# A change to a kernel

A Trainium2 kernel in Tile. Each change is traced through the code before it is run; then its result is given, and at the end why.

## The inputs

From the reference program:

~~~python
D_MODEL = 2048
BATCH = 1
SEQ = 256
DEPTH = 2
DEC_BATCH = 8
DEC_SEQ = 4
PAST_LEN = 2048
PAGE_SIZE = 128
S5_WIDTH = D_MODEL // 2
CONV_WIDTH = D_MODEL - S5_WIDTH
S5_GROUP_CH = 16
S5_GROUPS = S5_WIDTH // S5_GROUP_CH
S5_STATE = 64
IN_COLS = S5_WIDTH + 2 * CONV_WIDTH
CONV_K = 31
D_FF = (11 * D_MODEL) // 4
FFN_K = 3
PE_DIM = 256
LN_EPS = 1e-5
DT_MIN = 1e-3
DT_MAX = 1e-1
ALPHA = (2.0 * DEPTH) ** 0.25
BETA = (8.0 * DEPTH) ** -0.25
kernel_name = "hymba_s5_conformer_convffn_deepnorm_step"
~~~

The reference program's inputs, by name, type and shape:

~~~text
x_prompt: float32 [1, 256, 2048]
x_sample: float32 [8, 4, 2048]
state_s5_re: float32 [2, 8, 64, 64]
state_s5_im: float32 [2, 8, 64, 64]
cache_conv: float32 [2, 8, 30, 1024]
cache_ffn_conv: float32 [2, 8, 2, 11264]
p_prompt: float32 [2, 1, 256, 256]
p_sample: float32 [2, 8, 4, 256]
w_in: float32 [2, 2048, 3072]
s5_lam_re: float32 [2, 64, 64]
s5_lam_im: float32 [2, 64, 64]
s5_log_dt: float32 [2, 64]
s5_b_re: float32 [2, 64, 64, 16]
s5_b_im: float32 [2, 64, 64, 16]
s5_c_re: float32 [2, 64, 16, 64]
s5_c_im: float32 [2, 64, 16, 64]
s5_d: float32 [2, 64, 16]
s5_w_glu: float32 [2, 1024, 1024]
conv_w: float32 [2, 31, 1024]
conv_b: float32 [2, 1024]
conv_ln_g: float32 [2, 1024]
conv_ln_b: float32 [2, 1024]
w_out: float32 [2, 2048, 2048]
ln1_g: float32 [2, 2048]
ln1_b: float32 [2, 2048]
ffn_w_up: float32 [2, 2048, 11264]
ffn_conv_w: float32 [2, 3, 11264]
ffn_conv_b: float32 [2, 11264]
ffn_w_down: float32 [2, 5632, 2048]
ln2_g: float32 [2, 2048]
ln2_b: float32 [2, 2048]
pe_w: float32 [2, 256, 2048]
pe_w_gate: float32 [2, 2048, 2048]
ln3_g: float32 [2, 2048]
ln3_b: float32 [2, 2048]
~~~

## The kernel

This version passes the check below. Parts that the changes do not touch are left out, as marked.

~~~python
from contextlib import ExitStack
import concourse.bass as bass
import concourse.tile as tile
from concourse import mybir
from concourse.masks import make_identity
F32 = mybir.dt.float32
F32R = mybir.dt.float32r
I32 = mybir.dt.int32
AF = mybir.ActivationFunctionType
OP = mybir.AluOpType
P = 128
DM = 2048
KD = DM // P
SEQ = 256
NB = 8
NT = 4
TOK = SEQ + NB * NT
DEPTH = 2
GROUPS = 64
ST = 64
CIN = 16
NPAIR = GROUPS // 2
S5C = 8
CVC = 8
CK = 31
FF = 44
FH = (15, 15, 14)
# ... lines 28 to 32 left out
CBW = CW + NB * CS
STW = CBW - 3
EW = 2 + SEQ + NB * 6
TG = TOK // 3
STEP = 4
NCH = TOK // STEP
UB = 8
SB = 8
SPLIT_AHEAD = 2
RAW_BUFS = 4
SUB_BUFS = 5
LO_BUFS = 4
RATE = (1.05, 0.9)
SETUP_RATE = 3
BANK = 1400.0
TICK = 2
U_LAG = 8000.0
BACK_LAG = 7000.0
LOAD_LAG = 8000.0
PS_LAG = 1500.0
PJ_LAG = 6000.0
Q_LAG = 3000.0
W1 = 8
MEAN = 4
B_LAG = 6000.0
M0_LAG = 8000.0
# ... lines 59 to 64 stand in the diff
NATIVE = 10
G_CUT = (32, 40, 64, 64)
U_AT = {1: [4], 2: [5], 3: [6], 4: [7]}
PRM = {}
_o = 0
for _n, _w in (("ln1_g", 16), ("ln1_b", 16), ("ln2_g", 16), ("ln2_b", 16),
               ("conv_b", 8), ("conv_ln_g", 8), ("conv_ln_b", 8), ("s5_d", 8),
               ("ffn_conv_w0", 88), ("ffn_conv_w1", 88), ("ffn_conv_w2", 88), ("ffn_conv_b", 88)):
    PRM[_n] = _o
    _o += _w
NPRM = _o
NMIX = PRM["ffn_conv_w0"]
EPARTS = ((0, 1), (2, 3, 4, 5), (6, 7), (8, 9), (10, 11, 12, 13), (14, 15))
def _order(mat, ms, ks, g):
    ms, ks = list(ms), list(ks)
    out = [(mat, k, m) for k in ks for m in ms[:g]]
    for m in ms[g:]:
        out += [(mat, k, m) for k in ks]
    return out
def layer_phases():
    ph = [("u0", _order("w_in", range(4), range(KD), 4))]
    for j in range(CVC):
        ph.append((f"p{j}", _order("w_in", [8 + j, 16 + j], range(KD), 0)))
        if j in U_AT:
            ph.append((f"v{j}", _order("w_in", U_AT[j], range(KD), 0)))
    ph.append(("g", _order("s5_w_glu", range(8), range(8), 4)))
    ph.append(("o", _order("w_out", range(KD), range(KD), 5)))
    for z, ms in enumerate(EPARTS[:3]):
        ph.append((f"e{z}", _order("pe_w", ms, range(PEK), 0)))
    j0 = 0
    for h, n in enumerate(FH):
        ms = [m for j in range(j0, j0 + n) for m in (j, FF + j)]
        ph.append((f"up{h}", _order("ffn_w_up", ms, range(KD), 5 if h == 0 else 0)))
# ... lines 98 to 101 left out
        ph.append((f"dn{h}", dn))
        j0 += n
    for z, ms in enumerate(EPARTS[3:]):
        ph.append((f"e{3 + z}", _order("pe_w", ms, range(PEK), 0)))
    ph.append(("pg", _order("pe_w_gate", range(KD), range(KD), 5)))
    return ph
PHASES = layer_phases()
NBLK = sum(len(b) for _, b in PHASES)
NUNIT = NBLK // UB
# ... lines 111 to 130 left out
class Core:
    def __init__(self, tc, a, ctx):
# ... lines 133 to 142 left out
        self.pos = 0
# ... lines 144 to 150 left out
    def stream_dma(self, upto):
        upto = min(upto, self.nblk // UB - 1)
        while self.next_dma <= upto:
            u = self.next_dma
            t = self.wp.tile([P, UB * P], F32, tag="wraw", name="wraw", bufs=RAW_BUFS)
            self.nc.sync.dma_start(t, self.a["wts"][u])
            self.raw[u] = t
            self.next_dma += 1
    def stream_hi(self, upto):
        upto = min(upto, self.nblk // SB - 1)
        while self.next_hi <= upto:
            s = self.next_hi
            if s < NATIVE:
                self.stream_dma(s)
                self.sub[s] = [self.raw.pop(s)]
# ... lines 166 to 169 left out
            hi = self.wp.tile([P, SB * P], F32R, tag="whi", name="whi", bufs=SUB_BUFS)
            self.nc.scalar.activation(hi, self.raw[s], AF.Copy)
            self.sub[s] = [hi]
            self.next_hi += 1
    def stream_lo(self, upto):
        upto = min(upto, self.nblk // SB - 1)
        while self.next_lo <= upto:
# ... lines 177 to 181 left out
            lo = self.wp.tile([P, SB * P], F32R, tag="wlo", name="wlo", bufs=LO_BUFS)
            self.V.tensor_tensor(lo, self.raw.pop(s), self.sub[s][0].bitcast(F32), OP.subtract)
            self.sub[s].append(lo)
            self.next_lo += 1
            self.freed.append((s + RAW_BUFS, self.dve_c + FREE_LAG))
    def next_block(self):
        s, o = divmod(self.pos, SB)
        if o == 0:
# ... lines 190 to 193 left out
            self.sub.pop(s - 1, None)
# ... lines 195 to 198 left out
        self.pos += 1
        return [w[:, o * P:(o + 1) * P] for w in self.sub[s]]
    def start(self, gen, rate):
        b = [gen, rate, 0.0]
        self.bg.append(b)
        return b
    def defer(self, n, fn):
        self.late.append([n, fn])
    def at(self, ns, fn):
        self.timed.append((self.pe_t + ns, fn))
# ... lines 209 to 213 left out
    def flush(self):
        while self.late:
            self.late.pop(0)[1]()
    def tick(self):
        for x in self.late:
            x[0] -= 1
        while self.late and self.late[0][0] <= 0:
            self.late.pop(0)[1]()
        while self.freed and self.freed[0][1] <= self.pe_t:
            self.stream_dma(self.freed.pop(0)[0])
# ... lines 224 to 266 left out
    def pipeline(self, n, stages):
        last = max(d for d, _ in stages)
        for t in range(n + last):
            for d, f in stages:
                if 0 <= t - d < n:
                    f(t - d)
            if t >= last:
                yield
    def lazy(self, gen):
        self.lz, self.lz_n = gen, 0
    def need(self, k):
        while self.lz is not None and self.lz_n <= k + LOOK:
            try:
                next(self.lz)
                self.lz_n += 1
            except StopIteration:
                self.lz = None
    def acc_tile(self):
        while self.evq and self.evq[0][0] <= self.acc_n - 5:
            self.evict()
        self.acc_n += 1
        return self.ps.tile([P, 512], F32, tag="acc", name="acc", bufs=5)
    def evict(self):
        self.evq.pop(0)[1]()
        self.ev_pos = self.pos
    def sums(self, blocks):
        tot = {}
        for _, k, m in blocks:
            tot[m] = tot.get(m, 0) + 1
        return tot, {m: 0 for m in tot}, {}
# ... lines 297 to 306 stand in the diff
            if m not in accs:
                if wide and len(accs) == 4:
                    accs[m] = (1 << 30, self.ps.tile([P, 512], F32, tag="one", name="acc5", bufs=1))
                else:
                    t = self.acc_tile()
                    accs[m] = (self.acc_n, t)
            out = accs[m][1][:, :TOK]
            n = seen[m]
            first, last = n == 0, n == tot[m] - 1
            if len(w) == 1:
                self.pe_t += 485.0
                nc.tensor.matmul(out, w[0], self.x32[k], start=first, stop=last)
            else:
# ... lines 320 to 328 stand in the diff
            seen[m] += 1
            if last:
                a, t = accs.pop(m)
                self.evq.append((a, lambda m=m, t=t: evac(m, t[:, :TOK])))
            if self.evq and self.pos - self.ev_pos >= EV_GAP:
                self.evict()
        while self.evq:
            self.evict()
    def strips(self, out, w, x, start, stop):
        for b in range(4):
            c = slice(32 * b, 32 * b + 32)
            self.nc.tensor.matmul(out[c], w[:, c], x, start=start, stop=stop, tile_position=(0, 32 * b))
    def ln_begin(self, n):
        return {"n": n, "i": 0}
    def ln_tile(self, tag, bufs=1):
        return self.lp.tile([P, TOK], F32, tag=tag, name=tag, bufs=bufs)
# ... lines 345 to 352 stand in the diff
        st["i"] += 1
        if i == 0:
            def mean():
                cps = self.ln_banks(st, 1)[0]
                nc.tensor.matmul(cps[:, :TOK], self.ones_d, v, start=True, stop=True)
                st["c"], st["s1"], st["s2"] = self.ln_tile("ln_c"), self.ln_tile("ln_s1"), self.ln_tile("ln_s2")
                nc.scalar.activation(st["c"], cps[:, :TOK], AF.Copy, scale=float(DM) / P)
                st["v0"] = v
            def first():
                self.V.tensor_tensor(v, v, st["c"], OP.subtract)
                nc.scalar.activation(st["s2"], v, AF.Square)
            self.defer(st.get("mean", 2) if st["n"] == DM else MEAN, mean)
            self.defer(2, first)
            return
        def shift():
            if not (last and st.get("pre")):
                self.V.tensor_tensor(v, v, st["c"], OP.subtract)
            st["q"] = self.ln_tile("ln_q", 1)
            nc.scalar.activation(st["q"], v, AF.Square)
        def add():
            if last:
                st["tail"] = (v, st["q"])
                return
            self.V.tensor_tensor(st["s1"], st["v0"] if i == 1 else st["s1"], v, OP.add)
            self.V.tensor_tensor(st["s2"], st["s2"], st["q"], OP.add)
        self.defer(1, shift)
        self.defer(2, add)
    def ln_pre(self, st, v, scale=1.0):
        def pre():
            st["pre"] = True
            self.V.scalar_tensor_tensor(v, v, scale, st["c"], op0=OP.mult, op1=OP.subtract)
        self.defer(3, pre)
    def ln_finish(self, st, fill=None, keep=False, subs=()):
        nc = self.nc
        ahead = fill and st["n"] == DM
        fill = fill or (lambda i: None)
        V = self.V
        full, col = self.ones_d, self.ones_d[:, 0:1]
        mul = float(DM) / st["n"]
        self.flush()
        b0, b1 = self.ln_banks(st, 2)
        tail = st["tail"]
        st["md"], st["r"] = b1[:, :TOK], b0[:, 8:8 + TOK]
        def stats(k, i, v):
            for z in range(3):
                nc.tensor.matmul(b0[:TG, 3 * i + z:3 * i + z + 1], v[:, TG * z:TG * z + TG], col,
                                 start=(k + i + z == 0), stop=(k + i + z == 4))
        stats(0, 0, st["s1"])
        stats(0, 1, st["s2"])
        nc.tensor.matmul(b1[:, :TOK], full, st["s1"], start=True, stop=False)
        fill(0)
        if ahead:
            self.stream_lo(self.pos // SB + SPLIT_AHEAD + 1)
        stats(1, 0, tail[0])
        nc.tensor.matmul(b1[:, :TOK], full, tail[0], start=False, stop=True)
        stats(1, 1, tail[1])
        q, t, w = [self.lp.tile([TG, 3], F32, tag=f"ln_n{k}", name=f"ln_n{k}", bufs=1) for k in range(3)]
        e = self.lp.tile([TG, 6], F32, tag="ln_ne", name="ln_ne", bufs=1)
        yi = self.lp.tile([TG, 3], I32, tag="ln_ni", name="ln_ni", bufs=1)
        if keep:
            t1 = self.ln_tile("ln_s1")
            nc.scalar.activation(t1, st["md"], AF.Copy, scale=mul)
            st["md"] = t1
        V.tensor_scalar(e, b0[:TG, 0:6], mul, None, op0=OP.mult)
        V.tensor_tensor(q, e[:, 0:3], e[:, 0:3], OP.mult)
        V.scalar_tensor_tensor(q, e[:, 3:6], EPS, q, op0=OP.add, op1=OP.subtract)
        V.tensor_scalar(yi, q.bitcast(I32), 1, None, op0=OP.logical_shift_right)
        V.tensor_scalar(yi, yi, -1.0, 1597463007.0, op0=OP.mult, op1=OP.add)
        y = yi.bitcast(F32)
        V.tensor_tensor(t, y, y, OP.mult)
        V.tensor_tensor(t, t, q, OP.mult)
        V.tensor_scalar(w, t, 0.375, -1.25, op0=OP.mult, op1=OP.add)
        V.tensor_tensor(t, t, w, OP.mult)
        V.scalar_tensor_tensor(w, t, 1.875, y, op0=OP.add, op1=OP.mult)
        V.tensor_tensor(t, w, w, OP.mult)
        V.scalar_tensor_tensor(t, t, 0.5, q, op0=OP.mult, op1=OP.mult)
        V.scalar_tensor_tensor(w, t, 1.5, w, op0=OP.subtract, op1=OP.mult)
        y = w
        dg = self.ln_tile("ln_q")[:TG].rearrange("p (z t) -> p z t", z=3)
# ... lines 432 to 440 stand in the diff
            t2 = self.ln_tile("ln_s2")
            nc.scalar.activation(t2, st["r"], AF.Copy)
            st["r"] = t2
    def ln_sub(self, st, v):
        nc = self.nc
        self.V.tensor_tensor(v, v, st["md"], OP.subtract)
    def ln_scale(self, st, v):
        t = self.ln_tile("ln_d", 2)
        self.V.tensor_tensor(t, v, st["r"], OP.mult)
        return t
    def split_hi(self, k, src, scale=1.0):
        self.nc.scalar.activation(self.xh[k], src, AF.Copy, scale=scale)
    def split_lo(self, k, src, scale=1.0):
        if scale == 1.0:
            self.V.tensor_tensor(self.xl[k], src, self.xh[k].bitcast(F32), OP.subtract)
        else:
            self.V.scalar_tensor_tensor(self.xl[k], src, scale, self.xh[k].bitcast(F32),
                                                op0=OP.mult, op1=OP.subtract)
    def split_x(self, k, src, scale=1.0):
        self.split_hi(k, src, scale)
        self.split_lo(k, src, scale)
    def xs(self, k):
        self.need(k)
        return self.xh[k], self.xl[k]
    def prm(self, name, i):
        if name in ("ln3_g", "ln3_b"):
# ... lines 467 to 471 left out
    def ln_layer(self, st, which, fill=None):
        nc = self.nc
        early = 3
        self.ln_finish(st, fill, subs=[lambda m=m: self.ln_sub(st, self.x32[m]) for m in range(early)])
        gb = [(self.prm(f"ln{which}_g", m), self.prm(f"ln{which}_b", m)) for m in range(KD)]
        def norm(m):
            t = self.ln_scale(st, self.x32[m])
            g, b = gb[m]
            nc.scalar.activation(self.xh[m], t, AF.Identity, bias=b, scale=g)
            nc.scalar.activation(self.x32[m], t, AF.Identity, bias=b, scale=g)
        def low(m):
            self.V.tensor_tensor(self.xl[m], self.x32[m], self.xh[m].bitcast(F32), OP.subtract)
        norm(0)
        if fill:
            fill(2)
        self.lazy(self.pipeline(KD, ((2, lambda m: m and norm(m)), (3, low),
                                     (0, lambda m: m < early or self.ln_sub(st, self.x32[m])))))
        self.need(-LOOK)
    def setup(self, mp):
# ... lines 491 to 493 left out
        room = [(self.stack_tile(mp).rearrange("p s w -> p (s w)"), 4 * STW // C)]
        room += [(self.sm[n].rearrange("p q i m -> p (q i m)"), k) for n, k in (("e", 16), ("o", 13))]
        used = [0]
        def tl(w=C):
            k = -(-w // C)
            while used[0] + k > room[0][1]:
                room.pop(0)
# ... lines 501 to 519 left out
        w = [tl() for _ in range(5)]
# ... lines 521 to 527 left out
        thl, t1, t2, f = tl(), tl(), tl(), tl()
        thr = mp.tile([P, C], F32R, tag="yw", name="thr", bufs=1)
# ... lines 530 to 532 left out
        V.tensor_scalar(t1, thh, C1, None, op0=OP.mult)
        V.tensor_scalar(t2, t1, MG, -MG, op0=OP.add, op1=OP.add)
        V.tensor_tensor(t1, t1, t2, OP.subtract)
# ... lines 536 to 538 left out
        V.tensor_tensor(f, t1, t2, OP.add)
# ... lines 540 to 542 left out
        V.tensor_scalar(t1, f, 4294967296.0, None, op0=OP.mult)
        V.tensor_copy(self.fint, t1)
        sn, sh, cm, cs = tl(), tl(), tl(), tl()
        yield None
        nc.scalar.activation(sn, f, AF.Sin, scale=6.283185307179586)
        nc.scalar.activation(sh, f, AF.Sin, scale=3.141592653589793)
# ... lines 549 to 557 left out
        V.tensor_tensor(t1, li, li, OP.mult)
        V.tensor_tensor(den, den, t1, OP.add)
# ... lines 560 to 572 left out
        V.tensor_tensor(t1, a1i, li, OP.mult)
        V.tensor_tensor(qr, qr, t1, OP.add)
        V.tensor_tensor(qr, qr, den, OP.mult)
        V.tensor_tensor(qi, a1i, lr, OP.mult)
        V.tensor_tensor(t1, nr, li, OP.mult)
        V.tensor_tensor(qi, qi, t1, OP.subtract)
# ... lines 579 to 582 left out
        u1 = [tl(3 * C).rearrange("p (k c) -> p k c", k=3) for _ in range(2)]
        qs = [tl(4 * C).rearrange("p (k c) -> p k c", k=4) for _ in range(2)]
        def cmul(o, x, y, n):
            w = [u[:, :n] for u in u1]
            y = [v.rearrange("p (k c) -> p k c", k=1).to_broadcast([P, n, C]) for v in y]
# ... lines 588 to 599 left out
        for _ in range(W1):
            yield None
        tp = self.ps.tile([P, 512], F32, tag="one", name="tp", bufs=1)
# ... lines 603 to 616 left out
    def wait(self, ns):
        t = self.pe_t + ns
        for _ in range(40):
# ... lines 620 to 626 left out
    def stack_tile(self, mp, j=0):
        if j % 2:
            return self.big_tile().bitcast(F32).rearrange("p (s w) -> p s w", s=4)
        return mp.tile([P, 4, STW], F32, tag="stack", name="stack", bufs=1)
# ... lines 631 to 648 left out
    def s5_into(self, m, bt, qb):
        V = self.V
        shp = [P, 4, 2, ST]
        V.tensor_tensor(m, qb, bt[:, :, 0:1].to_broadcast(shp), OP.mult)
        V.tensor_tensor(qb, qb, bt[:, :, 1:2].to_broadcast(shp), OP.mult)
# ... lines 654 to 657 left out
    def s5_out(self, l, c, cc, bc, pw, bs, work):
        nc, V = self.nc, self.V
        sl = slice(l * NPAIR + 4 * c, l * NPAIR + 4 * c + 4)
        shp = [P, 4, 4, 2 * CIN]
        m1, m2 = work(shp), work(shp)
        cb = cc.rearrange("p q i o -> p q (i o)").rearrange("p q (k w) -> p q k w", k=1).to_broadcast(shp)
        ap = [self.aP[:, i, :, sl].rearrange("p k q -> p q k").rearrange("p q (k o) -> p q k o", o=1)
              .to_broadcast(shp) for i in range(2)]
# ... lines 666 to 671 left out
        nc.scalar.activation(pw[:, :, 0, 0], cc[:, :, 0], AF.Copy)
        nc.scalar.activation(pw[:, :, 1, 0], cc[:, :, 1], AF.Copy, scale=-1.0)
        yield 1.0
        shp = [P, 4, 2 * CIN]
        s1, s2 = work(shp), work(shp)
        bb = bc.rearrange("p q i o -> p q (i o)")
        qq = [self.q[:, i, sl].rearrange("p (q o) -> p q o", o=1).to_broadcast(shp) for i in range(2)]
# ... lines 679 to 685 left out
    def s5_steps(self, bs, pw, kp):
        nc = self.nc
        kps = self.ps.tile([P, 512], F32, tag="one", name="kps", bufs=1)
# ... lines 689 to 695 left out
        for g in range(2):
            nc.scalar.activation(kp[:, 3:7, g], kv, AF.Copy, scale=self.mask2[:, g:g + 1])
    def s5_early(self, l, pool):
        nc, V, eng = self.nc, self.V, self.nc.sync
        def once(n, shp):
            return pool.tile(shp, F32, name=n, tag=n, bufs=1)
# ... lines 702 to 707 left out
        def work(shp):
            n = 1
            for d in shp[1:]:
                n *= d
            t = pool.tile([P, 512], F32, tag="sw", name="sw", bufs=3)[:, :n]
            if len(shp) == 3:
                return t.rearrange("p (a b) -> p a b", b=shp[2])
            return t.rearrange("p (a b c) -> p a b c", b=shp[2], c=shp[3])
        for c in range(S5C):
# ... lines 717 to 722 left out
            ed, od, kd = [self.dp.tile(shp, F32, tag=f"{n}_d{c}", name=f"{n}_d{c}", bufs=1) for n, shp in (
# ... lines 724 to 732 left out
            k0 = kp[:, 3].rearrange("p g o -> p (g o)")
            V.scalar_tensor_tensor(k0, self.eye, sd[:, c:c + 1], k0, op0=OP.mult, op1=OP.add)
# ... lines 735 to 738 left out
    def s5(self, l, mp):
# ... lines 740 to 742 left out
        def once(n, shp):
            return mp.tile(shp, F32, name=n, tag=n, bufs=1)
# ... lines 745 to 760 left out
        def work(shp):
            while finals:
                finals.pop(0)()
            n = 1
            for d in shp[1:]:
                n *= d
            t = mp.tile([P, 2 * N4], F32, tag="sw", name="sw", bufs=4)[:, :n]
            if len(shp) == 3:
                return t.rearrange("p (a b) -> p a b", b=shp[2])
            return t.rearrange("p (a b c) -> p a b c", b=shp[2], c=shp[3])
        def initial():
            hw = mp.tile([P, NPAIR, NB], F32, name="hw", tag="yw")
            shp = [P, NPAIR, NB]
            sl = slice(l * NPAIR, (l + 1) * NPAIR)
            ar, ai = [self.aP[:, i, 3, sl].rearrange("p (c o) -> p c o", o=1).to_broadcast(shp) for i in range(2)]
# ... lines 776 to 782 left out
        def load_e(c, eng, bt=None):
            if early:
                e = mp.tile([P, 4, 2, ST], F32, name="sbt", tag="sbt", bufs=1)
                eng.dma_start(e, early[c][0])
                return (e,)
            bt = bt or self.s5_load(l, c, mp, eng, "b")
            return bt, self.s5_load(l, c, mp, eng, "q")
# ... lines 790 to 794 left out
        def load_o(c, eng):
            if early:
                o = mp.tile([P, 4, 2, 4, CIN], F32, name="sqb", tag="sqb", bufs=1)
# ... lines 798 to 800 left out
            return self.s5_load(l, c, mp, eng, "o")
        def load_u(c):
            us = mp.tile([P, 4, NCH], F32, name="ust", tag="ust", bufs=2)
# ... lines 804 to 807 left out
        def make_e(c, bt, qb=None):
# ... lines 809 to 814 left out
            for g in range(2):
                nc.scalar.activation(ef[:, :, g * ST:(g + 1) * ST], mf, AF.Copy, scale=self.mask2[:, g:g + 1])
        def make_o(c, cc, bc=None):
            if early:
                pk = cc
            else:
# ... lines 821 to 828 left out
                k0 = kp[:, 3].rearrange("p g o -> p (g o)")
                V.scalar_tensor_tensor(k0, self.eye, self.prm("s5_d", c), k0, op0=OP.mult, op1=OP.add)
# ... lines 831 to 837 left out
            for g in range(2):
                h = slice(g * ST, (g + 1) * ST)
                nc.scalar.activation(of[h, :, :, g], pf[h], AF.Copy)
# ... lines 841 to 847 left out
        def tables(c):
            tb = mp.tile([P, 2, N4], I32, tag="stb", name="stb", bufs=1)
            shp = [P, 4, NCH]
            f = self.fint[:, cols(c)].rearrange("p (q o) -> p q o", o=1).to_broadcast(shp)
            n = self.tix.rearrange("p (o n) -> p o n", o=1).to_broadcast(shp)
            tv = tb.rearrange("p k (q n) -> p k q n", n=NCH)
            G.tensor_tensor(tv[:, 1], n, f, OP.mult)
            G.tensor_tensor(tb[:, 0], tb[:, 1], self.quart.to_broadcast([P, N4]), OP.add)
            m = self.mag[:, cols(c)].rearrange("p (q o) -> p q o", o=1).to_broadcast(shp)
            k = self.keep.rearrange("p (o n) -> p o n", o=1).to_broadcast(shp)
# ... lines 858 to 860 left out
            self.at(2500.0, lambda: nc.scalar.activation(f, tb, AF.Sin, scale=6.283185307179586 / 4294967296.0))
            return f
        def inject(us):
            v = self.ps.tile([P, 2, 512], F32, tag="two", name="bu", bufs=1)
# ... lines 865 to 869 left out
        def scan(c, v, tb):
            shp = [P, 2, N4]
            cosb, sinb = [tb[:, k:k + 1].to_broadcast(shp) for k in range(2)]
            A, B = work(shp), work(shp)
# ... lines 874 to 901 left out
            finals.append(final)
        def project(c, us):
            y = self.ps.tile([P, 512], F32, tag="one", name="y", bufs=1)
# ... lines 905 to 911 left out
        def gelu(c, y):
            y5 = mp.tile([P, N4], F32, tag="y5", name="y5", bufs=1)
            w = mp.tile([P, N4], F32, tag="yw", name="yw", bufs=1)
            nc.scalar.activation(w, y[:, :N4], AF.Square)
            nc.scalar.activation(y5, y[:, :N4], AF.Copy)
            self.at(PS_LAG + 1000.0, lambda: state.update(y=False))
            nc.scalar.activation(w, w, AF.Identity, bias=1.0, scale=0.044715)
            yield from self.wait(1500.0)
            V.tensor_tensor(w, w, y5, OP.mult)
            nc.scalar.activation(w, w, AF.Tanh, scale=0.7978845608028654)
# ... lines 922 to 927 left out
            def back():
                for q in range(4):
                    nc.sync.dma_start(u[32 * q:32 * q + 32], dv[:, :, q])
                self.gdone.append((c, self.pe_t + LOAD_LAG))
# ... lines 932 to 936 left out
        def prep():
# ... lines 938 to 944 left out
            for c in range(S5C):
# ... lines 946 to 949 left out
                if c + 1 < S5C:
                    self.at(B_LAG, lambda: nxt.append(load_e(c + 1, nc.sync)))
                yield from make_o(c, *go)
                if c + 1 < S5C:
# ... lines 954 to 956 left out
                    ge = nxt.pop()
                    yield from self.wait(3000.0)
            self.rate = RATE[l]
        def main():
# ... lines 961 to 965 left out
            for c in range(S5C):
# ... lines 967 to 975 left out
                streams.insert(0, tail(c, us.pop(c)))
# ... lines 977 to 983 left out
        def tail(c, us):
            yield from self.wait(PJ_LAG)
            while finals:
                finals.pop(0)()
# ... lines 988 to 996 left out
        bt0 = None if early else self.s5_load(l, 0, mp, nc.gpsimd, "b")
        if l:
            G.tensor_copy(kp[:, 0, 0, 0:1], self.x32[0][:, 0:1])
        G.memset(bs, 0.0)
        G.memset(kp[:, 0:3], 0.0)
        G.memset(H[:, :, :, 0:1], 0.0)
        if l == 0:
            self.rate = SETUP_RATE
            yield from self.setup(mp)
        us, ready = {}, set()
        streams = [loads(), prep(), main()]
        yield from self.among(streams)
        nc.gpsimd.dma_start(a["fin"][l], fin)
    def mixer(self, l, ph):
        nc, a = self.nc, self.a
        V = self.V
        with self.tc.tile_pool(name="mx", bufs=1) as mp:
            self.u32 = [mp.tile([P, TOK], F32, name=f"u32_{c}", tag=f"u32_{c}") for c in range(S5C)]
            cvo = [mp.tile([P, TOK], F32, name=f"cvo_{c}", tag=f"cvo_{c}") for c in range(CVC)]
            self.u_d, self.gdone = {}, []
            scan = self.scan = self.start(self.s5(l, mp), 0.0)
            def ev_u(m, acc):
                t = self.u32[m].rearrange("p (s n) -> p s n", s=STEP)
                nc.scalar.activation(t, acc.rearrange("p (n s) -> p s n", s=STEP), AF.Copy)
                d = self.dp.tile([P, STEP, NCH], F32, tag=f"u_d{m}", name=f"u_d{m}", bufs=1)
                nc.gpsimd.dma_start(d, t)
# ... lines 1023 to 1032 stand in the diff
                def back(eng):
                    for s in range(4):
                        eng.dma_start(out[32 * s:32 * s + 32], d[:, s:s + STW].rearrange("(b c) w -> c b w", b=4))
                back(nc.gpsimd if j < CVC - 1 else nc.sync)
                nc.gpsimd.dma_start(a["convo"][l, j], d)
                stacks[j] = out
            def window(t, b, off):
                w = t[:, b, off:off + (NB - 1) * CS + NT]
                return bass.AP(tensor=w.tensor, offset=w.offset, ap=[list(w.ap[0]), [CS, NB], [1, NT]])
            gsplit = set()
            def split_g(force=False, n=S5C):
                while n and self.gdone and (force or self.gdone[0][1] <= self.pe_t):
                    c = self.gdone.pop(0)[0]
                    self.split_x(8 + c, self.u32[c])
                    gsplit.add(c)
                    n -= 1
            def conv(j):
                st, cw = stacks.pop(j), cws.pop(j)
                o = self.acc_tile()
                for k in range(8):
                    self.tick()
                    self.pe_t += 500.0
                    if j == CVC - 3 and k >= 4:
                        split_g(n=1)
                    for b in range(4):
                        nc.tensor.matmul(o[32 * b:32 * b + 32, :SEQ], cw[:, b, k], st[:, b, 4 * k:4 * k + SEQ],
                                         start=(k == 0), stop=False, tile_position=(0, 32 * b))
                    for b in range(4):
                        nc.tensor.matmul(o[32 * b:32 * b + 32, SEQ:TOK], cw[:, b, k], window(st, b, CW + 4 * k),
# ... lines 1062 to 1067 stand in the diff
                d = self.dp.tile([P, CBW], F32, tag="cb_d", name="cb_d", bufs=2)
                cbuf[j] = (cb, d)
                part = {}
                def ev(m, acc):
                    t = mp.tile([P, TOK], F32, tag="cvt", name="cvt", bufs=3)
                    if m < 16:
                        nc.scalar.activation(t, acc, AF.Copy, scale=0.5)
                        part["v"] = t
                        return
                    nc.scalar.activation(t, acc, AF.Tanh, scale=0.5)
                    v = part["v"]
                    def glu():
                        V.scalar_tensor_tensor(cb[:, 30:30 + SEQ], t[:, :SEQ], 1.0, v[:, :SEQ],
                                               op0=OP.add, op1=OP.mult)
                        new = cb[:, CW:].rearrange("p (b t) -> p b t", t=CS)[:, :, CK - 1:CK - 1 + NT]
                        V.scalar_tensor_tensor(new, t[:, SEQ:].rearrange("p (b t) -> p b t", t=NT), 1.0,
                                               v[:, SEQ:].rearrange("p (b t) -> p b t", t=NT),
                                               op0=OP.add, op1=OP.mult)
                        nc.gpsimd.dma_start(d, cb)
                        part["done"] = True
                    self.defer(2, glu)
                self.run(ph[f"p{j}"], self.xs, ev)
                if j > 1:
                    conv(j - 2)
                if j:
                    taps(j - 1)
                while "done" not in part:
                    self.late.pop(0)[1]()
# ... lines 1096 to 1098 left out
            def xs_g(k):
# ... lines 1100 to 1104 left out
                return self.xh[8 + k], self.xl[8 + k]
            def ev_g(m, acc):
                t = mp.tile([P, TOK], F32, tag="cvt", name="gt", bufs=3)
                nc.scalar.activation(t, acc, AF.Tanh, scale=0.25)
                w = mp.tile([P, TOK], F32, tag="cvt", name="gt", bufs=3)
# ... lines 1110 to 1115 left out
            conv(CVC - 2)
            taps(CVC - 1)
            self.run(ph["g"][G_CUT[0] - 12:G_CUT[0]], xs_g, ev_g, sums)
            self.finish(scan)
            conv(CVC - 1)
            def fill(z):
                self.run(ph["g"][G_CUT[z]:G_CUT[z + 1]], xs_g, ev_g, sums)
            fill(0)
            self.flush()
            self.ln_finish(cst, lambda z: z and fill(z), keep=True)
            th = {}
            def c_norm(j):
                t = self.ln_scale(cst, cvo[j])
                nc.scalar.activation(cvo[j], t, AF.Identity, bias=self.prm("conv_ln_b", j),
                                     scale=self.prm("conv_ln_g", j))
                nc.scalar.activation(t, cvo[j], AF.Tanh, scale=0.5)
                th[j] = t
            def c_silu(j):
                V.scalar_tensor_tensor(cvo[j], th.pop(j), 1.0, cvo[j], op0=OP.add, op1=OP.mult)
                self.split_hi(8 + j, cvo[j], 0.5)
            self.lazy(self.pipeline(CVC, ((0, lambda j: self.ln_sub(cst, cvo[j])), (1, c_norm), (2, c_silu),
                                          (3, lambda j: self.split_lo(8 + j, cvo[j], 0.5)))))
            if G_CUT[2] < G_CUT[3]:
                fill(2)
            self.load_p(l, mp)
            st = self.ln_begin(DM)
            def xs_o(k):
                self.need(min(k - 3, 7) - LOOK)
                return self.xh[k], self.xl[k]
# ... lines 1145 to 1152 left out
    def load_p(self, l, mp):
# ... lines 1154 to 1157 left out
        p32 = mp.tile([P, PEK, TOK], F32, name="p32", tag="sw", bufs=4)
        nc.sync.dma_start(p32, self.a["pt"][l])
        nc.scalar.activation(self.phi, p32, AF.Copy)
        self.V.tensor_tensor(self.plo, p32, self.phi.bitcast(F32), OP.subtract)
    def embed_part(self, ph, z, e):
        self.run(ph[f"e{z}"], lambda k: (self.phi[:, k], self.plo[:, k]),
                 lambda m, acc: self.nc.scalar.activation(e[m % 8], acc, AF.Copy, scale=0.5))
    def ffn(self, l, ph, st, e8):
        nc, a = self.nc, self.a
        V = self.V
        with self.tc.tile_pool(name="ff", bufs=1) as fp:
# ... lines 1169 to 1181 left out
            def ev_up(m, acc):
# ... lines 1183 to 1188 left out
                nc.scalar.activation(e[:, 2:2 + SEQ], acc[:, :SEQ], AF.Copy)
                nc.scalar.activation(es[:, :, 2:6], acc[:, SEQ:].rearrange("p (b t) -> p b t", t=NT), AF.Copy)
                o = fp.tile([P, EW], F32, tag="fo", name="fo", bufs=3)
                w = EW - 2
                nc.scalar.activation(o[:, :w], e[:, 2:EW], AF.Identity,
                                     bias=self.prm("ffn_conv_b", m), scale=self.prm("ffn_conv_w2", m))
# ... lines 1195 to 1203 left out
                g = half.pop(j)
                th = fp.tile([P, EW], F32, tag="fth", name="fth", bufs=3)
                nc.scalar.activation(th[:, :w], g[:, :w], AF.Tanh, scale=0.5)
# ... lines 1207 to 1212 left out
                nc.scalar.activation(hh[i], h, AF.Copy, scale=0.5)
# ... lines 1214 to 1218 left out
            def ev_dn(m, acc):
                V.tensor_tensor(self.x32[m], self.x32[m], acc, OP.add)
                if last:
# ... lines 1222 to 1225 left out
            for h, n in enumerate(FH):
                last = h == len(FH) - 1
# ... lines 1228 to 1235 left out
                if last and l + 1 < DEPTH:
# ... lines 1237 to 1242 left out
    def embed(self, l, ph, st, e8):
        nc, a = self.nc, self.a
        V = self.V
        with self.tc.tile_pool(name="pg", bufs=1) as ep:
            e = e8 + [ep.tile([P, TOK], F32, name=f"e{m}", tag=f"e{m}") for m in range(8, KD)]
            self.ln_layer(st, 2, lambda z: self.embed_part(ph, 3 + z, e[8:]))
            st3 = self.ln_begin(DM)
            st3["mean"] = 4
            def ev(m, acc):
                t = ep.tile([P, TOK], F32, tag="et", name="et", bufs=2)
                nc.scalar.activation(t, acc, AF.Tanh, scale=0.5)
                V.scalar_tensor_tensor(t, t, 1.0, e[m], op0=OP.add, op1=OP.mult)
                V.scalar_tensor_tensor(self.x32[m], self.x32[m], 1.0 if m == KD - 1 else ALPHA, t,
                                       op0=OP.mult, op1=OP.add)
                self.ln_acc(st3, self.x32[m], m == KD - 1)
                if m == 6:
                    self.ln_pre(st3, self.x32[KD - 1], ALPHA)
            self.run(ph["pg"], self.xs, ev, wide=True)
        if l + 1 < DEPTH:
            self.ln_layer(st3, 3)
            return
        own = (0, 1, 2, 7, 10, 13)
        led = [m for m in range(KD) if m not in own]
        shifted, x = {}, self.x32
        def shift(m):
            t = self.acc_tile()[:, :TOK]
            nc.tensor.matmul(t, self.ident, x[m], start=True, stop=False)
            nc.tensor.matmul(t, self.ident, st3["nm"], start=False, stop=True)
            shifted[m] = t
        def fill(z):
            if z == 1:
                st3["nm"] = self.ln_tile("ln_c")
                nc.scalar.activation(st3["nm"], st3["md"], AF.Copy, scale=-1.0)
                for m in led[:3]:
                    shift(m)
        self.ln_finish(st3, fill, subs=[lambda m=m: self.ln_sub(st3, x[m]) for m in own[:3]])
        r = self.ln_tile("ln_s1")
        nc.scalar.activation(r, st3["r"], AF.Copy)
        rest = led[3:]
        for m in range(KD):
            if m in own:
                if m > own[2]:
                    self.ln_sub(st3, x[m])
                V.tensor_tensor(x[m], x[m], r if m > own[2] else st3["r"], OP.mult)
            else:
                V.tensor_tensor(x[m], shifted.pop(m), r, OP.mult)
            while rest and len(shifted) < 5:
                shift(rest.pop(0))
            g, b = self.prm("ln3_g", m), self.prm("ln3_b", m)
            if m in (5, 9, 12):
# ... lines 1293 to 1299 stand in the diff
        self.pp = ctx.enter_context(tc.tile_pool(name="pp", bufs=1))
        self.wp = ctx.enter_context(tc.tile_pool(name="wp", bufs=1))
        self.lp = ctx.enter_context(tc.tile_pool(name="lp", bufs=1))
        self.ps = ctx.enter_context(tc.tile_pool(name="ps", bufs=1, space=bass.MemoryType.PSUM))
        self.dp = ctx.enter_context(tc.tile_pool(name="dp", bufs=1, space=bass.MemoryType.DRAM))
        pp = self.pp
        self.x32 = [pp.tile([P, TOK], F32, name=f"x32_{k}") for k in range(KD)]
        self.xh = [pp.tile([P, TOK], F32R, name=f"xh_{k}") for k in range(KD)]
        self.xl = [pp.tile([P, TOK], F32R, name=f"xl_{k}") for k in range(KD)]
        self.ones_d = pp.tile([P, P], F32, name="ones_d")
        self.ident = pp.tile([P, P], F32, name="ident")
        self.quart = pp.tile([P, 1], I32, name="quart")
        self.tix = pp.tile([P, NCH], I32, name="tix")
        self.keep = pp.tile([P, NCH], F32, name="keep")
        self.eye = pp.tile([P, 32], F32, name="eye")
        for k in range(KD):
            nc.sync.dma_start(self.x32[k], a["xt"][k])
            if k % 2 and k < 2 * RAW_BUFS:
                self.stream_dma(k // 2)
        nc.vector.memset(self.ones_d, 1.0 / DM)
        warm = self.lp.tile([P, 1], F32, tag="warm", name="warm", bufs=1)
        nc.scalar.activation(warm, self.ones_d[:, 0:1], AF.Silu)
        make_identity(nc, self.ident)
        nc.gpsimd.memset(self.quart, 1 << 30)
        e = SEQ // STEP
        nc.gpsimd.iota(self.tix[:, :e], pattern=[[STEP, e]], base=0, channel_multiplier=0)
        nc.gpsimd.memset(self.tix[:, e:], 0)
        nc.gpsimd.memset(self.keep, 0.0)
        nc.gpsimd.memset(self.keep[:, 1:e], 1.0)
        nc.gpsimd.tensor_tensor(self.eye, self.ident[:, 0:32], self.ident[:, 32:64], OP.add)
        for k in (64, 96):
            nc.gpsimd.tensor_tensor(self.eye, self.eye, self.ident[:, k:k + 32], OP.add)
# ... lines 1332 to 1344 left out
        for l in range(DEPTH):
# ... lines 1346 to 1349 left out
            with tc.tile_pool(name="e8", bufs=1) as ep:
# ... lines 1351 to 1353 left out
        assert self.pos == self.nblk
# ... lines 1355 to 1357 left out
def _pack(inp):
    import numpy as np
    f = {k: np.asarray(v, dtype=np.float32) for k, v in inp.items()}
    o = {}
    wts = np.empty((DEPTH, NUNIT, P, UB, P), np.float32)
    seq = [b for _, bl in PHASES for b in bl]
    for mat in sorted({b[0] for b in seq}):
        idx = np.array([i for i, b in enumerate(seq) if b[0] == mat])
        ks = np.array([seq[i][1] for i in idx])
        ms = np.array([seq[i][2] for i in idx])
        for l in range(DEPTH):
            w = f[mat][l]
            w = w.reshape(w.shape[0] // P, P, w.shape[1] // P, P).transpose(0, 2, 1, 3)
            wts[l, idx // UB, :, idx % UB, :] = w[ks, ms]
    o["wts"] = wts.reshape(DEPTH * NUNIT, P, UB * P)
    def feat(xp, xs):
        x = np.concatenate([xp.reshape(SEQ, -1), xs.reshape(NB * NT, -1)], 0)
        return np.ascontiguousarray(x.T)
    o["xt"] = feat(f["x_prompt"], f["x_sample"]).reshape(KD, P, TOK)
    o["pt"] = np.stack([feat(f["p_prompt"][l], f["p_sample"][l]).reshape(PEK, P, TOK).transpose(1, 0, 2)
                        for l in range(DEPTH)])
    prm = np.zeros((DEPTH, P, NPRM), np.float32)
    for l in range(DEPTH):
        def put(name, v):
            v = v.reshape(-1, P).T
            prm[l, :, PRM[name]:PRM[name] + v.shape[1]] = v
        for n in ("ln1_g", "ln1_b", "ln2_g", "ln2_b", "conv_b", "conv_ln_g", "conv_ln_b",
                  "ffn_conv_b", "s5_d"):
            put(n, f[n][l])
        for t in range(3):
            put(f"ffn_conv_w{t}", f["ffn_conv_w"][l, t])
    o["prm"] = prm
    o["ln3"] = np.stack([f[n].reshape(DEPTH, KD, P) for n in ("ln3_g", "ln3_b")], 1).transpose(3, 0, 1, 2)
    def st(v):
        return v.reshape(DEPTH, NPAIR, 2, ST).transpose(2, 3, 0, 1).reshape(P, DEPTH * NPAIR)
    ld = np.broadcast_to(f["s5_log_dt"][..., None], (DEPTH, GROUPS, ST))
    o["s5par"] = np.stack([st(f["s5_lam_re"]), st(f["s5_lam_im"]), st(ld)], 1)
    b = np.stack([f[n].reshape(DEPTH, S5C, 4, 2, ST, CIN) for n in ("s5_b_re", "s5_b_im")], 4)
    b = b.transpose(0, 1, 3, 6, 2, 4, 5).reshape(DEPTH, S5C, 1, 32, 4, 2, ST)
    o["s5b"] = np.broadcast_to(b, (DEPTH, S5C, 4, 32, 4, 2, ST)).reshape(DEPTH, S5C, P, 4, 2, ST)
    def by_state(names, order):
        v = np.stack([f[n].transpose(order).reshape(DEPTH, NPAIR, 2, ST, CIN) for n in names], 2)
        return v.transpose(0, 3, 4, 1, 2, 5).reshape(DEPTH, P, NPAIR, 2, CIN)
    o["s5bs"] = by_state(("s5_b_re", "s5_b_im"), (0, 1, 2, 3))
# ... lines 1402 to 1414 stand in the diff
        cv[..., CW + b * CS:CW + b * CS + CK - 1] = cc[:, :, :, b]
    o["convi"] = cv
    o["ffni"] = f["cache_ffn_conv"].reshape(DEPTH, NB, 2, 2, FF, P).transpose(0, 5, 4, 3, 1, 2)
    m2 = np.zeros((P, 2), np.float32)
    for g in range(8):
        m2[g * CIN:(g + 1) * CIN, g % 2] = 1.0
    o["mask2"] = m2
    return {k: np.ascontiguousarray(v) for k, v in o.items()}
OUTS = {
    "y": (KD, P, TOK),
    "fin": (DEPTH, P, NPAIR, 2, 9),
    "convo": (DEPTH, CVC, P, CBW),
    "ffno": (DEPTH, P, FF, 2, 9, 2),
}
def _unpack(r):
    import numpy as np
    y = r["y"].reshape(DM, TOK)
    yp = np.ascontiguousarray(y[:, :SEQ].T).reshape(1, SEQ, DM)
    ys = np.ascontiguousarray(y[:, SEQ:].T).reshape(NB, NT, DM)
    fin = r["fin"].reshape(DEPTH, 2, ST, NPAIR, 2, 9).transpose(4, 0, 5, 3, 1, 2)
    fin = np.ascontiguousarray(fin).reshape(2, DEPTH, 9, GROUPS, ST)
    co = r["convo"]
    cp = np.ascontiguousarray(co[..., SEQ:SEQ + CK - 1].transpose(0, 3, 1, 2)).reshape(DEPTH, 1, CK - 1, CVC * P)
    cs = co[..., CW:].reshape(DEPTH, CVC, P, NB, CS)[..., NT:NT + CK - 1]
    cs = np.ascontiguousarray(cs.transpose(0, 3, 4, 1, 2)).reshape(DEPTH, NB, CK - 1, CVC * P)
    ff = np.ascontiguousarray(r["ffno"].transpose(0, 4, 5, 3, 2, 1)).reshape(DEPTH, 9, 2, 2 * FF * P)
# ... lines 1441 to 1457 left out
~~~

## The check

Each version is built for the chip and then run in the instruction-level simulator with its race detector on. The run must end, and the outputs must be finite and agree with the reference within bounds. A version can fail by a data race, a semaphore race, a deadlock, NaN or inf, wrong values, a read of memory that it has not written, or a refusal by the build. The simulator fills memory that was never written with NaN and refuses most reads of bytes that still belong to an earlier tile. Tile gives a tile its slot at its first write; tiles of one tag take their slots in the order in which the code first writes them, while other ready work may be reordered; a deadlock over slots is found when the kernel is built.

## Change 1, to the kernel above

~~~diff
--- before.py
+++ after.py
@@ -59,6 +59,7 @@
 L0_LAG = 4000.0
 LOOK = 1
 FREE_LAG = 500.0
+LATE_LOW = 2
 EARLY_LAG = 7000.0
 EARLY_RATE = 0.5
 EV_GAP = 10
@@ -297,10 +298,12 @@
     def run(self, blocks, xs, evac, sums=None, wide=False):
         nc = self.nc
         tot, seen, accs = sums or self.sums(blocks)
-        k0, pend = blocks[0][1], []
+        lead, pend = [], []
         for _, k, m in blocks:
-            if pend and k != k0:
-                for out, w, xl in pend:
+            if k not in lead and len(lead) < LATE_LOW:
+                lead.append(k)
+            if pend and (k not in lead or seen[m] == tot[m] - 1 or self.pos // SB > pend[0][0] + 1):
+                for _, out, w, xl in pend:
                     nc.tensor.matmul(out, w, xl, start=False, stop=False)
                 pend = []
             w = self.next_block()
@@ -320,9 +323,9 @@
                 xh, xl = xs(k)
                 self.pe_t += 400.0
                 nc.tensor.matmul(out, w[0], xh, start=first, stop=False)
-                if k == k0 and not last and (pend or not seen[m]):
+                if k in lead and not last and (pend or not seen[m]):
                     nc.tensor.matmul(out, w[1], xh, start=False, stop=False)
-                    pend.append((out, w[0], xl))
+                    pend.append(((self.pos - 1) // SB, out, w[0], xl))
                 else:
                     nc.tensor.matmul(out, w[0], xl, start=False, stop=False)
                     nc.tensor.matmul(out, w[1], xh, start=False, stop=last)
@@ -345,8 +348,10 @@
     def ln_banks(self, st, n):
         if st["n"] != DM:
             return [self.acc_tile() for _ in range(n)]
-        t = self.ps.tile([P, 2, 512], F32, tag="two", name="lnp", bufs=1)
-        return [t[:, i] for i in range(n)]
+        t = [self.ps.tile([P, 2, 512], F32, tag="two", name="lnp", bufs=1)[:, 0]]
+        if n > 1:
+            t.append(self.ps.tile([P, 512], F32, tag="one", name="lnm", bufs=1))
+        return t
     def ln_acc(self, st, v, last=False):
         nc = self.nc
         i = st["i"]
@@ -432,9 +437,9 @@
         V.scalar_tensor_tensor(dg, self.ident[:TG, :TG].rearrange("p (o t) -> p o t", o=1).to_broadcast([TG, 3, TG]),
                                -float(DM), y.rearrange("p (z o) -> p z o", o=1).to_broadcast([TG, 3, TG]),
                                op0=OP.mult, op1=OP.mult)
+        fill(1)
         for f in subs:
             f()
-        fill(1)
         nc.tensor.matmul(b0[:, 8:8 + TOK], self.ones_d[:TG], dg.rearrange("p z t -> p (z t)"),
                          start=True, stop=True)
         if keep:
@@ -1023,10 +1028,18 @@
                 self.u_d[m] = (d, self.pe_t + U_LAG)
             self.run(ph["u0"], self.xs, ev_u)
             cst = self.ln_begin(CVC * P)
-            stacks, cbuf, cws = {}, {}, {}
+            stacks, cbuf, cws, wts = {}, {}, {}, {}
+            def load_w(j):
+                wts[j] = mp.tile([P, 32], F32, tag="cwt", name="cwt", bufs=2)
+                nc.sync.dma_start(wts[j], a["convt"][l, j])
             def taps(j):
+                if j + 1 < CVC:
+                    load_w(j + 1)
                 cws[j] = mp.tile([P, 4, 8, 32], F32, tag="cw", name="cw", bufs=1)
-                nc.gpsimd.dma_start(cws[j], a["convw"][l, j])
+                shp = [P, 32, 32]
+                nc.gpsimd.tensor_tensor(cws[j].rearrange("p b k o -> p (b k) o"),
+                                        wts.pop(j).rearrange("p (w o) -> p w o", o=1).to_broadcast(shp),
+                                        self.eye.rearrange("p (w o) -> p w o", w=1).to_broadcast(shp), OP.mult)
             def stack(j):
                 cb, d = cbuf.pop(j)
                 out = self.stack_tile(mp, j)
@@ -1062,6 +1075,7 @@
                                          start=False, stop=(k == 7), tile_position=(0, 32 * b))
                 nc.scalar.activation(cvo[j], o[:, :TOK], AF.Identity, bias=self.prm("conv_b", j))
                 self.ln_acc(cst, cvo[j], j == CVC - 1)
+            load_w(0)
             for j in range(CVC):
                 cb = mp.tile([P, CBW], F32, tag="cbuf", name="cbuf", bufs=1)
                 nc.gpsimd.dma_start(cb, a["convi"][l, j])
@@ -1293,7 +1307,7 @@
                 V.tensor_scalar(x[m], x[m], g, b, op0=OP.mult, op1=OP.add)
             else:
                 nc.scalar.activation(x[m], x[m], AF.Identity, bias=b, scale=g)
-            (nc.gpsimd if m % 2 else nc.sync).dma_start(a["y"][m], x[m])
+            nc.sync.dma_start(a["y"][m], x[m])
     def build(self):
         nc, tc, a = self.nc, self.tc, self.a
         ctx = self.ctx
@@ -1402,13 +1416,10 @@
     o["s5c"] = by_state(("s5_c_re", "s5_c_im"), (0, 1, 3, 2))
     o["h0"] = np.stack([f[n].reshape(DEPTH, NB, NPAIR, 2, ST).transpose(0, 3, 4, 2, 1).reshape(DEPTH, P, NPAIR, NB)
                         for n in ("state_s5_re", "state_s5_im")], 3)
-    cw = np.zeros((DEPTH, CVC, 4, 32, 4, 8, 32), np.float32)
     w = np.zeros((DEPTH, 32, CVC * P), np.float32)
     w[:, :CK] = f["conv_w"]
     w = w.reshape(DEPTH, 8, 4, CVC, 4, 32).transpose(0, 3, 2, 5, 4, 1)
-    for i in range(32):
-        cw[:, :, :, i, :, :, i] = w[:, :, :, i]
-    o["convw"] = cw.reshape(DEPTH, CVC, P, 4, 8, 32)
+    o["convt"] = w.reshape(DEPTH, CVC, P, 32)
     cv = np.zeros((DEPTH, CVC, P, CBW), np.float32)
     cc = f["cache_conv"].reshape(DEPTH, NB, CK - 1, CVC, P).transpose(0, 3, 4, 1, 2)
     for b in range(NB):
~~~

### Trace

1. The hunks, in order.
 - `LATE_LOW = 2` is a new constant.
 - `run`, first part: `k0` becomes a list `lead`; `pend` is flushed on a new condition.
 - `run`, second part: entries gain a sub-unit number, and two k values can defer the product `w[0]*xl`.
 - `ln_banks`: for DM, bank 0 of tag "two", plus a separate tile "lnm" in tag "one" when n = 2.
 - `ln_finish`: `fill(1)` moves before the `subs` loop.
 - Mixer: new tag "cwt" (`[P, 32]`, two slots) is loaded on sync; `cw` is built on GpSimd instead of loaded.
 - `load_w(0)` precedes the loop.
 - All `y` stores go to sync.
 - `_pack`: `convw` is replaced by `convt`, shape (DEPTH, CVC, 128, 32).

2. Is a deferred product always issued before its group closes? In "u0" the order is k-major over m = 0..3. Block (0,0) has `lead=[0]`, start=True, then `w[1]*xh`, and the low product pends. At k=1, `lead=[0,1]`; `pend` is not empty, so these defer too. At k=2, `k not in lead` flushes everything. For PEK = 2 (256/128), k=1 has `seen[m] == tot[m] - 1`, which flushes before the block that carries `stop=last`, and `not last` keeps that block out of `pend`. An entry of any m therefore precedes that m's last block.

3. Can a partial run end with entries pending? The printed slice `ph["g"][20:32]` holds k=5..7 with `seen[m]` = 5, so `(pend or not seen[m])` is false. The slice 32:40 is m=4 with k=0..7: k=0 and 1 defer and k=2 flushes. 40:64 is three such columns, and at a new column k=0 is again in `lead` with `seen` 0. `G_CUT[2] < G_CUT[3]` is false, so `fill(2)` never runs there. A phase that completes every m ends on a flush. The slice before block 20 and the order `dn` are left out; any phase run whole is covered by the last-block test.

4. Does a deferred `w[0]` outlive its slot? The recorded number is `(self.pos - 1) // SB`, taken after `pos += 1`, so it is the block's own unit s. The test before `next_block` flushes when the next block lies in s+2 or later. Wide phases use 5 columns, so two k values span 10 blocks: starting at offset 7 they would touch s, s+1 and s+2, and the flush comes at the first block of s+2. With `SUB_BUFS = 5`, the slot of s is rewritten by s+5. While blocks of s+1 run, a lookahead of 2 reaches s+3, and even one more reaches s+4. The exact call is in left-out lines of `next_block`. `sub.pop(s - 1)` removes only a Python list entry; the access pattern in `pend` still names the tile, so its read counts among the accessors. Native units have `len(w) == 1` and never enter `pend`.

5. PSUM accumulation: each group has its own bank, the first matmul has start=True, and the rest accumulate. The deferral permutes additions only. The Trainium skill's PSUM page says MATMULs complete in program order and `first_mm` clears its bank's bits; no second group shares an accumulator bank, so nothing is lost.

6. PSUM count: "acc" 5 + "two" 2 + "one" 1 = 8 banks, unchanged. In `ln_finish`, `b0` now lies in "two" and `b1` in "one". `b0` columns 0..5 hold statistics read by `V.tensor_scalar(e, b0[:TG, 0:6], ...)`; then the `r` matmul restarts at columns 8..295. `md` lives alone in "lnm". No bits are shared between them. `mean` asks for n=1 and receives only the "two" tile, so it does not allocate "one".

7. Who else uses "one"? `acc5`, `tp`, `kps` and `y`. The critical case is printed in `embed`: `self.ln_layer(st, 2, ...)` and then `self.run(ph["pg"], self.xs, ev, wide=True)`. At block 5 of "pg", `len(accs) == 4` and `acc5` takes "one". By then `need(-LOOK)` has made one `next`, giving t=0..3 and `ln_sub` up to m=3; `xs(0)` adds one more, up to m=4. So `ln_sub(5)` to `ln_sub(15)`, which read `md` in "lnm", are traced after the first write of `acc5`, in the same single slot.

8. Is that a cycle? The release of "lnm" depends on all its accessors, so `acc5` (m=4, k=0) waits for `ln_sub(15)`. What does `ln_sub(15)` wait for? It is `V.tensor_tensor(v, v, st["md"], OP.subtract)`: it needs `x32[15]` and `md`, both complete before "pg" begins. It takes no slot and reads no product of "pg". VectorE work traced ahead of it, such as `lo` for a later unit, may wait on `wlo` slots freed by matmuls behind `acc5`. If VectorE had to keep trace order, this could close a loop: "pg" with 5 columns reaches k=11 only after 55 blocks, about 7 units, against `LO_BUFS = 4`.

9. That loop needs fixed trace order, which the stated scheduling does not impose: only first writes within a tag keep their order, and other ready work may be reordered. `ln_sub(5..15)` are ready once `md` stands, so they can be placed before the blocked `lo`. No data edge leads from `acc5` back to them: `norm` uses `ln_d`, `xh` and `r`, and none feeds `ln_sub`. The cost is a stall of the fifth column. The suspicion remains as a risk if the scheduler's reach is limited, but the dependence graph is acyclic.

10. The same test for `kps` and `y`: a background `kps` write while "lnm" is live waits for the same ready subtractions, and its reads follow directly in `s5_steps`. Before `ln_finish`, `acc5` of a wide run is evacuated, since `run` ends with `while self.evq: self.evict()`. No read of a replaced tile follows, since a slot passes on only after its accessors.

11. `fill(1)` before `subs`: in the final norm, `fill(1)` reads `st3["md"]`, set early in `ln_finish` and written by the matmuls with stop=True already traced. The `led` and `own` sets are disjoint, so `shift` never reads an `x[m]` that the moved subtractions alter. In `embed` the fill writes `e[8:]` and accumulators and advances the weight stream; it alters no `x[m]`.

12. The cw build: old data put `w[r,i,b,k]` at partition 32r+i, column (b,k,i). `convt` flattens (4,32) to the partition and (4,8) to 32 columns. `eye` is the sum of the four 32-column pieces of the identity, so `eye[p,o]` is 1 exactly when p mod 32 = o. The product `[P, 32, 32]` equals the old table, finite zeros included. Operands are SBUF fp32, so GpSimd's lack of PSUM access does not bite; the GPSIMD page's warning on cross-core reads does not apply either, as each partition is read and written in place.

13. Slots of "cwt": `load_w(0)`, then `taps(0)` issues load 1 and reads 0; `taps(1)` issues load 2 into slot 0, whose reader was in `taps(0)`; `taps(7)` loads nothing. `taps(j-1)` follows `conv(j-2)`, so the single `cw` slot has had its last reader traced. The growth is small and the pool total cannot be formed. How `a` is filled from `_pack` is in left-out lines.

14. The `y` stores only change the issuing queue; their data dependence on `x[m]` is unchanged.

15. Weighing: no wrong value, stale read or illegal operand follows from the printed lines. The riskiest access is `acc5` taking "one" while later `ln_sub` still read "lnm"; it is closed by `V.tensor_tensor(v, v, st["md"], OP.subtract)` needing nothing from "pg". The forecast is a pass, with a slot deadlock as the main alternative.

Verdict before the run: it passes the check (chance of passing: 70 in 100).

### Result

The version deadlocked.

~~~text
DeadlockException: Deadlock detected!
Tile acc5_5514 (needed by I-5515, InstMatmult from kernel.py::325) is waiting for a slot of tag 'one' of pool 'ps' (bufs=1); all of that tag's slots are held by lnm_5364.
Tile wraw_5619 (needed by I-5620, InstDMACopy from kernel.py::157) is waiting for a slot of tag 'wraw' (without tag= or offset=, a tile's tag is its name) of pool 'wp' (bufs=4); all of that tag's slots are held by wraw_5428, wraw_5446, wraw_5533, wraw_5583.
Tile wlo_5581 (needed by I-5582, InstTensorTensor from kernel.py::125) is waiting for a slot of tag 'wlo' (without tag= or offset=, a tile's tag is its name) of pool 'wp' (bufs=4); all of that tag's slots are held by wlo_5374, wlo_5392, wlo_5494, wlo_5531.
Tile whi_5579 (needed by I-5580, InstActivation from kernel.py::172) is waiting for a slot of tag 'whi' (without tag= or offset=, a tile's tag is its name) of pool 'wp' (bufs=5); all of that tag's slots are held by whi_5277, whi_5372, whi_5437, whi_5492, whi_5529.
If the tiles on a line above must be live at the same time, raise bufs= for their tag or give some of them another tag.
  line 1465, in kernel: with tile.TileContext(nc) as tc:
~~~

## Trying a fix

Steps 7 and 8 found it: `acc5_5514`, for I-5515, waits on tag "one", held by `lnm_5364`, whose later `ln_sub` reads are traced behind the blocked `wlo_5581`. Step 9 wrongly dismissed this. `md` must leave "one"; tag "two" already has its bank.

~~~diff
--- before.py
+++ after.py
@@ -349,8 +349,6 @@
         if st["n"] != DM:
             return [self.acc_tile() for _ in range(n)]
-        t = [self.ps.tile([P, 2, 512], F32, tag="two", name="lnp", bufs=1)[:, 0]]
-        if n > 1:
-            t.append(self.ps.tile([P, 512], F32, tag="one", name="lnm", bufs=1))
-        return t
+        t = self.ps.tile([P, 2, 512], F32, tag="two", name="lnp", bufs=1)
+        return [t[:, i] for i in range(n)]
     def ln_acc(self, st, v, last=False):
         nc = self.nc
~~~

`md` and `r` again take the two banks of `lnp`, so `acc5`, `kps` and `y` no longer wait for a normalization, and PSUM stays at 8 banks. The deferred products, the `fill(1)` order and the built `cw` remain. A deferred read of unit s is traced before the likely hi write of s+5, so five `whi` slots suffice. The residual risk is a fault in the new GpSimd table or its left-out input plumbing, hidden so far by the deadlock. Chance of passing: 87 in 100.

The patched version passed the check.

The run confirms that the wait on tag `one` is gone and that no further fault stops the build or the simulation; it was not run on a chip. The try argued the `whi` count from left-out lines; the build would have found a deadlock over those slots and found none, but how many slots are spare stays unknown. The patch cures the fault. It gives up the separate `lnm` tile, so `md` and `r` are released together. Copying `md` to SBUF, as `keep` does, might also release `lnm` before the wide run; no run tested it.

## Why change 1 failed

The deciding rule is that a slot passes on only after its holder's last access, which is how Tile releases a tile; the check states that a slot is taken at the first write, but not when it passes on. No data edge runs from the fifth accumulator to the remaining subtractions. The link between them is likely the VectorE work traced in front of those subtractions, past which they were not placed. In the original passing kernel both statistics banks lay in tag "two", so a wide run took its fifth bank without waiting for a normalization.

On a chip. The build stops while the instructions are being ordered, so no program exists and nothing reaches a chip.

The trace in hindsight. Step 9 went wrong. Step 8 had the loop, the blocking `lo` and the 55 blocks against `LO_BUFS = 4`. Step 9 dismissed it with "so they can be placed before the blocked `lo`". That turned "may be reordered" into a promise that ready work always overtakes work waiting for a slot. The printed code showed a one-slot tag held across about seven units of stream while each weight ring has four or five slots, with `stream_lo` and `ln_sub` both on VectorE; an acyclic data graph did not settle that. Step 10 rested on the same promise when it let a `kps` write wait for "the same ready subtractions", and step 15 inherited the error.

Step 7 named "pg" as the critical run. The ids are likely too early for it: the first layer's "up0", which `_order` also gives five leading columns, likely follows a `ln_layer` sooner. The message names no phase, and that call is left out. Steps 2 to 5 and 12 concern parts that the patched version keeps, and it passed with them; no run tested any of them alone. The trace named no second fault, and the run of the patched version showed none.

To carry over. When a tile moves to another tag, find its last reader as traced, lazy generators included, and the next first write that needs its slot; if that write comes first, count the ring slots filled between them. Do not rely on permitted reordering to break a wait that runs through work on the last reader's own engine.
